# A change to a kernel

A Trainium2 kernel in raw Bass. Each change is traced through the code before it is run; then its result is given, and at the end why.

## The inputs

From the reference program:

~~~python
D_MODEL = 1024
BATCH = 1
SEQ = 128
DEPTH = 2
DEC_BATCH = 1
DEC_SEQ = 256
PAST_LEN = 128
GRID_W = 64
N_BRANCH = 4
BRANCH_W = D_MODEL // 4
POOL_GROUPS = 4
POOL_GC = BRANCH_W // POOL_GROUPS
POOL_WINDOWS = (2, 4, 8, 16)
DA_HEADS = 4
DA_HD = BRANCH_W // DA_HEADS
DA_D = DA_HD // 2
FT_GROUPS = 4
FT_GC = BRANCH_W // FT_GROUPS
MLA_HEADS = 4
MLA_NOPE = 64
MLA_ROPE = 32
MLA_V = 64
MLA_QK = MLA_NOPE + MLA_ROPE
Q_LORA = 192
KV_LORA = 128
FFN_HIDDEN = 2816
CONV_W = 3
ROPE_BASE = 10000.0
EPS = 1e-6
Q_BLOCK = 128
GATE_COLS = N_BRANCH * D_MODEL
POOL_COLS = BRANCH_W
DA_COLS = 3 * DA_HEADS * DA_HD
FT_COLS = BRANCH_W
MLA_COLS = Q_LORA + KV_LORA + MLA_ROPE
IN_COLS = GATE_COLS + POOL_COLS + DA_COLS + FT_COLS + MLA_COLS
IN_SPLITS = [GATE_COLS, GATE_COLS + POOL_COLS, GATE_COLS + POOL_COLS + DA_COLS,
             GATE_COLS + POOL_COLS + DA_COLS + FT_COLS]
kernel_name = 'hybrid_diffusion_prefix_trunk_step'
~~~

The reference program's inputs, by name, type and shape:

~~~text
x_prompt: float32 [1, 128, 1024]
x_sample: float32 [1, 256, 1024]
c: float32 [1, 1024]
c_ctx: float32 [1024]
cache_diff_k: float32 [1, 2, 128, 4, 64]
cache_diff_v: float32 [1, 2, 128, 4, 64]
cache_mla_ckv: float32 [1, 2, 128, 128]
cache_mla_krope: float32 [1, 2, 128, 32]
w_ada: float32 [2, 1024, 6144]
b_ada: float32 [2, 6144]
g_norm1: float32 [2, 1024]
g_norm2: float32 [2, 1024]
w_in: float32 [2, 1024, 5728]
pool_w: float32 [2, 4, 64, 64]
pool_scale: float32 [2, 256]
diff_qnorm: float32 [2, 32]
diff_knorm: float32 [2, 32]
diff_lambda: float32 [2, 4, 32]
diff_subln: float32 [2, 64]
mla_qa_norm: float32 [2, 192]
w_uq: float32 [2, 192, 384]
mla_kv_norm: float32 [2, 128]
w_ukv: float32 [2, 128, 512]
mla_qnorm: float32 [2, 96]
mla_knorm: float32 [2, 96]
w_branch: float32 [2, 4, 256, 1024]
w_out: float32 [2, 1024, 1024]
w_up: float32 [2, 1024, 5632]
conv_w: float32 [2, 3, 5632]
conv_b: float32 [2, 5632]
w_down: float32 [2, 2816, 1024]
~~~

## The kernel

This version passes the check below. Parts that the changes do not touch are left out, as marked.

~~~python
# ... lines 1 to 3 stand in the diff
from concourse import mybir
F32 = mybir.dt.float32
F32R = mybir.dt.float32r
ACT = mybir.ActivationFunctionType
ALU = mybir.AluOpType
AX = mybir.AxisListType.X
P = 128
D = 1024
KD = D // P
DEPTH = 2
CTX, LAT, PAST = 128, 256, 128
L0 = CTX
TOK = CTX + LAT
GRID_W = 64
HEADS = 4
HD = 64
DAD = 32
QKW = 96
NOPE, ROPE, VW = 64, 32, 64
QL, KVL = 192, 128
FFN = 2816
FB = FFN // P
EPS = 1e-6
WINDOWS = (2, 4, 8, 16)
UNIT = KD * P
SLOTS = 4
U_MIX, U_GATE, U_BR, U_OUT, U_UP, U_DN = 13, 32, 8, 8, 2 * FB, 3 * KD
G0 = U_MIX
B0 = G0 + U_GATE
O0 = B0 + U_BR
P0 = O0 + U_OUT
D0 = P0 + U_UP
UNITS = D0 + U_DN
SKIP = 7
ADA = 48
HEAD = 16
# ... lines 40 to 62 stand in the diff
SINGLE = (16, 17)
UQ_BANK, UK_BANK = (3, 2, 6, 7), (2, 6, 7, 4)
FOURIER_BANK, POOL_BANK = (5, 2, 6), (3, 7)
STEPS = 24
MIX = ["xa0", "xa1", "q0", "q1", "k0", "k1", "xc0", "xc1", "v0", "v1", "cq", "ckv", "cqr"]
PJ = {n: i for i, n in enumerate(("xa0", "xa1", "xc0", "xc1", "q0", "q1", "k0", "k1", "cq", "ckv", "cqr"))}
SPLIT_ORDER = (0, 1, 4, 5, 2, 3, 6, 7)
SQUARES = 5
BRANCH = [(d, n) for d in range(2) for n in range(3)] + [(0, 3), (1, 3)] + [(d, n) for d in range(2, KD) for n in range(4)]
BRANCH_BANK = [(0, 1, 3, 6, 2, 4, 5)[use % 7] for use in range(len(BRANCH))]
OUT_BANK = (2, 5, 4, 0)
SUM_BANK = (4, 3)
GATED = 4
MERGED_AT = [BRANCH.index((d, 3)) + 1 for d in range(KD)]
HEAD_PARAMS = 8 + 8 + ADA
PCOL, _n = {}, 0
for _name, _w in (("g1", 8), ("g2", 8), ("b_ada", ADA), ("conv_w", 3 * 2 * FB), ("conv_b", 2 * FB),
                  ("pool_scale", 2), ("qn", 1), ("kn", 1), ("subln", 1), ("one_minus_init", 1),
                  ("lam_init", 1), ("lam", 4 * DAD), ("qa_a", 1), ("qa_b", 1), ("kvn", 1),
                  ("mqn", 1), ("mkn", 1), ("w_uq_a", HEADS * QKW), ("w_uq_b", HEADS * QKW),
                  ("w_ukv", HEADS * (NOPE + VW)), ("pool_w", 2 * P)):
    PCOL[_name] = (_n, _n + _w)
    _n += _w
PW = _n
SQUARED = ("q0", "q1", "k0", "k1", "cq", "ckv", "cqr")
CCOL = {n: (i * P, (i + 1) * P) for i, n in enumerate(("ones", "ident", "ones32", "ones64"))}
# ... lines 89 to 97 left out
HALF_C, HALF_L = CTX // 2 + 1, LAT // 2 + 1
# ... lines 99 to 116 left out
def program(nc, stream, start_w, ada_w, ada_rows, start_ada, params, caches, consts, time_consts, x_in, cond,
            y_out, k_out, v_out, ckv_out, krope_out):
    ctx = ExitStack()
    with ctx:
        def tile(name, width, offset, dt=F32, parts=P):
            offset = -(-offset // 32) * 32
            return nc.alloc_sbuf_tensor_at(name, [parts, width], dt, offset=offset), offset + 4 * width
# ... lines 124 to 128 left out
        x_t, o = tile("x", KD * TOK, o)
        ahi_t, o = tile("act_hi", KD * TOK, o, F32R)
        late_t, _ = tile("gated_late", KD * TOK, o)
        alo_at = -(-o // 32) * 32
        alo_t, o = tile("act_lo", KD * TOK, o, F32R)
        raw, whi, wlo = [], [], []
        for s in range(SLOTS):
            wlo.append(tile(f"w_lo{s}", UNIT, o, F32R)[0])
            t, o = tile(f"w_raw{s}", UNIT, o)
            raw.append(t)
            t, o = tile(f"w_hi{s}", UNIT, o, F32R)
            whi.append(t)
        ada, ada_at = [], o
        for s in range(2):
            t, o = tile(f"ada{s}", UNIT, o)
            ada.append(t)
        par, o = tile("params", PW, o)
        cn, o = tile("consts", CW, o)
        ca, o = tile("cached", HC, o)
        wide_t, o = tile("wide", KD * TOK, o)
        mod_t, o = tile("mod", ADA * 2, o)
        sc1_t, o = tile("scale1", 2 * KD, o)
        sc2_t, o = tile("scale2", 2 * KD, o)
        cond_t, o = tile("cond", 2 * KD, o)
# ... lines 153 to 159 stand in the diff
        tc, o = tile("time_consts", TW, tail)
        wa_t, o = tile("window_a", 2 * PADDED, o)
        wb_t, o = tile("window_b", 2 * PADDED, o)
        rs_at = -(-max(o, top + 7 * 4 * SKIP * P) // 32) * 32
        o = rs_at
        rs_t, o = tile("rstd", 4 * (TOK + PAST), o)
        z_t, o = tile("pool_z", 3 * 2 * P, o)
        fa_t, o = tile("fourier_a", 3 * 4 * P, o)
        prep_end = o
        gate_b, o = tile("gates_b", (U_GATE - PREP_GATES) * TOK, tail)
        o = max(o, prep_end)
        first_at = o
        br_t, o = tile("branch", 8 * TOK, o)
        val_at = o
        val_t, o = tile("val", 3 * HEADS * HD, o)
        vm_t, o = tile("mla_val", 4 * HEADS * VW, o)
        att = o
        pj_t, o = tile("proj", len(PJ) * TOK, att)
        qm_t, o = tile("mla_q", HEADS * TOK, o)
        km_t, o = tile("mla_k", HEADS * TOK, o)
        kmp_t, o = tile("mla_k_past", HEADS * PAST, o)
        lamp_t = tile("lam_prod", 2 * DAD, o)[0]
        pt_t, o = tile("probs_t", 384, o)
        rt_t, rt_end = tile("rope_tmp", 2 * LAT, nc.sbuf_usable_end - 4 * 2 * LAT - 32)
        assert o <= rt_end - 4 * 2 * LAT and rt_end <= nc.sbuf_usable_end, (o, nc.sbuf_usable_end)
        brh_t, o = tile("branch_hi", 6 * TOK, att, F32R)
        brl_t, _ = tile("branch_lo", 8 * TOK, first_at, F32R)
        mhi_t, o = tile("merged_hi", KD * TOK, o, F32R)
        mlo_t, o = tile("merged_lo", KD * TOK, o, F32R)
        ms_t, ms_end = tile("merge_sum", 4 * TOK, val_at)
        assert ms_end <= att
        assert o <= nc.sbuf_usable_end, (o, nc.sbuf_usable_end)
        ghi_t, o = tile("mlp_hi", FB * TOK, top, F32R)
        glo_t, o = tile("mlp_lo", FB * TOK, o, F32R)
        heada_t, heada_end = tile("ada_head_a", (KD - HOLE_LOW) * UNIT, o)
# ... lines 195 to 201 stand in the diff
        start_raw, start_hi, start_lo = [], [], []
        o, free = top, []
        for end in (rs_at, val_at):
            while o + 4 * SKIP * P <= end:
                free.append(o)
                o += 4 * SKIP * P
            o = rs_at + 4 * TOK
        for j in range(KD):
            start_raw.append(tile(f"start_raw{j}", SKIP * P, free[2 * j])[0])
            start_lo.append(tile(f"start_lo{j}", SKIP * P, free[2 * j], F32R)[0])
            start_hi.append(tile(f"start_hi{j}", SKIP * P, free[2 * j + 1], F32R)[0])
        start_ada_buf = [tile("start_ada0", 2 * UNIT, ada_at)[0]]
        o = rt_end - 4 * 2 * LAT - 4 * 2 * UNIT * (START_ADA - 1)
        assert o >= val_at
        for n in range(1, START_ADA):
            t, o = tile(f"start_ada{n}", 2 * UNIT, o)
            start_ada_buf.append(t)
        assert o <= rt_end - 4 * 2 * LAT
        late = blocks(late_t)
        x, ahi, alo, wide = blocks(x_t), blocks(ahi_t), blocks(alo_t), blocks(wide_t)
        mhi, mlo, br, pj = blocks(mhi_t), blocks(mlo_t), blocks(br_t), blocks(pj_t)
        brl, brh = blocks(brl_t), blocks(brh_t)
        ghi, glo = blocks(ghi_t), blocks(glo_t)
# ... lines 225 to 234 left out
        branch_hi = [brh[:, SPLIT_ORDER.index(b)] if b < 6 else ahi[:, b] for b in range(8)]
        branch_bank = [BRANCH_BANK[BRANCH.index((d, n))] for d in range(KD) for n in range(4)]
# ... lines 237 to 253 left out
        def pc(name, a=0, b=None, p0=0, p1=P):
            lo, hi = PCOL[name]
# ... lines 256 to 275 left out
        rows_read, spread_stored, spread_loaded = sem("rows_read"), sem("spread_stored"), sem("spread_loaded")
# ... lines 277 to 310 left out
        br_hi, br_lo = sem("branch_hi"), sem("branch_lo")
        br_done, gated_ready, merged_ready, mrg_hi, mrg_lo = (
            sem(n) for n in ("branch_done", "gated_ready", "merged_ready", "merged_hi", "merged_lo"))
        x1_ready, x2_ready = sem("x1_ready"), sem("x2_ready")
        tap1, conv_g, conv_v, mlp_tanh, mlp_full, mlp_hi, mlp_lo = (
            sem(n) for n in ("tap1", "conv_gate", "conv_val", "mlp_tanh", "mlp_full", "mlp_hi", "mlp_lo"))
        FROM = 1
        block = ctx.enter_context(nc.Block())
        @block.sync
        def _(sp):
            def load_ada(n):
                c = RING[n]
                sp.wait_ge(ada_done, max(RING[n - 2] + 1, HEAD) if n >= 2 else HEAD)
                sp.dma_start(ada[n % 2][:, :], ada_w[c - HEAD:c - HEAD + 1, :, :].rearrange("a p n -> (a p) n")).then_inc(ada_loaded[n % 2], 16)
            def load_norm_ada(l, n):
                c = NORM_ADA[l] + n
                sp.dma_start(norm_ada[n][:, :], ada_w[c - HEAD:c - HEAD + 1, :, :].rearrange("a p n -> (a p) n")
                             ).then_inc(norm_ada_loaded[n // 4], 16)
            def load_hole_ada(n):
                c = HOLE_ADA + n
                sp.dma_start(hole[n], ada_w[c - HEAD:c - HEAD + 1, :, :].rearrange("a p n -> (a p) n")
                             ).then_inc(hole_ada_loaded[n // 4], 16)
            def load_rows(b):
# ... lines 334 to 340 stand in the diff
                c0, c1 = h * KD // 2 * TOK, (h + 1) * KD // 2 * TOK
                sp.dma_start(x_t[:, c0:c1], x_in[:, c0:c1]).then_inc(x_loaded[h], 16)
            sp.dma_start(par[:, 0:HEAD_PARAMS], params[0:1, :, 0:HEAD_PARAMS].rearrange("a p n -> (a p) n")
                         ).then_inc(head_par_loaded, 16)
            for j in range(KD):
                if j >= START_ADA:
                    sp.wait_ge(ada_done, 2 * (j - START_ADA + 1))
                sp.dma_start(start_ada_buf[j % START_ADA][:, :], start_ada[j:j + 1, :, :].rearrange("a p n -> (a p) n")
                             ).then_inc(start_ada_loaded[j % START_ADA], 16)
                sp.dma_start(start_raw[j][:, :], start_w[j:j + 1, :, :].rearrange("a p n -> (a p) n")
                             ).then_inc(start_w_loaded[j], 16)
            for l in range(DEPTH):
                def load_unit(u, i=0):
                    n = l * UNITS + i * SLOTS + u - SKIP
                    if n >= SLOTS:
                        sp.wait_ge(unit_done, FROM + SKIP + n - SLOTS + 1)
                    sp.dma_start(raw[n % SLOTS][:, :],
                                 stream[n:n + 1, :, :].rearrange("a p n -> (a p) n")
                                 ).then_inc(raw_loaded[n % SLOTS], 16)
                def load_params(c0, c1, done):
                    sp.dma_start(par[:, c0:c1], params[l:l + 1, :, c0:c1].rearrange("a p n -> (a p) n")).then_inc(done, 16)
                if l == 0:
                    for u in range(SKIP, SKIP + SLOTS):
                        load_unit(u)
                load_params(HEAD_PARAMS, PW, par_loaded)
                sp.dma_start(ca[:, :], caches[l:l + 1, :, :].rearrange("a p n -> (a p) n")).then_inc(par_loaded, 16)
# ... lines 367 to 377 stand in the diff
                        for t in range(2):
                            sp.dma_start(cond_rows[t, :, :].rearrange("k p -> p k"), conds[:, :, t]).then_inc(spread_stored, 16)
                sp.dma_start(tc[:, :], time_consts).then_inc(tc_loaded, 16)
                first_step = G0 + PREP_GATES
                for u in range(SLOTS if l else SKIP + SLOTS, first_step + SLOTS):
                    load_unit(u)
                    if l == 0 and u - SLOTS in MIX_ADA:
# ... lines 385 to 391 stand in the diff
                            load_ada(ring)
                            ring += 1
                    load_unit(first_step + SLOTS + i)
                for u in range(first_step + SLOTS + STEPS, O0 + SLOTS):
                    load_unit(u)
                sp.wait_ge(gated_ready, FROM + (l + 1) * KD * 4)
                for n in range(4):
                    load_norm_ada(l, n)
                for u in range(O0 + SLOTS, P0 + SLOTS):
                    load_unit(u)
                    if u - O0 - SLOTS in (1, 2, 3, 4):
# ... lines 403 to 419 stand in the diff
                                     ).then_inc(head_par_loaded, 16)
                if l < DEPTH - 1:
                    for n, u in enumerate(range(D0 + SLOTS, UNITS + SLOTS)):
                        load_unit(u)
                        if n == 1:
# ... lines 425 to 432 stand in the diff
            for k0, k1 in ((0, 6), (6, 7), (7, 8)):
                sp.wait_ge(x2_ready, FROM + (DEPTH - 1) * KD + k1)
                sp.dma_start(y_out[:, k0 * TOK:k1 * TOK], x_t[:, k0 * TOK:k1 * TOK]).then_inc(y_stored, 16)
            sp.wait_ge(y_stored, 48)
            sp.wait_ge(stored, 16 * 4 * DEPTH)
        @block.gpsimd
        def _(pool):
            nc.gpsimd.memset(small[:, 0:1], EPS).then_inc(eps_ready, 1)
            own = Links(pool, pool_own)
            for l in range(DEPTH):
                def sum_squares(n):
                    at = (l * 2 + n - 1) * SQUARES
                    pool.wait_ge(sq_ready, at + 2)
                    own(nc.gpsimd.tensor_tensor(wide[:, 0:2, :], wide[:, 0:2, :], wide[:, 2:4, :], ALU.add))
                    pool.wait_ge(sq_ready, at + 3)
                    own(nc.gpsimd.tensor_tensor(wide[:, 4, :], wide[:, 4, :], wide[:, 5, :], ALU.add))
                    own.wait(1)
                    own(nc.gpsimd.tensor_tensor(wide[:, 0, :], wide[:, 0, :], wide[:, 1, :], ALU.add))
                    own.wait()
                    nc.gpsimd.tensor_tensor(wide[:, 0, :], wide[:, 0, :], wide[:, 4, :], ALU.add).then_inc(sq_summed, 1)
                if l > 0:
                    sum_squares(0)
                G, pieces = nc.gpsimd, ((PAD, 0, CTX), (2 * PAD + CTX, L0, LAT))
# ... lines 456 to 476 left out
                for rows, w in ((dn, win_b), (up, win_a)):
                    for c, t, n in pieces:
                        own(G.tensor_tensor(w[rows, :, c:c + n], w[rows, :, c:c + n], counts[rows, :, t:t + n], ALU.mult))
# ... lines 480 to 490 left out
                for i, (rows, w) in enumerate(((dn, win_b), (up, win_a))):
                    for c, t, n in pieces:
                        G.tensor_tensor(zz[rows, 0:2, t:t + n], w[rows, :, c:c + n], src[rows, :, t:t + n], ALU.subtract
# ... lines 494 to 496 left out
                for b in range(2):
                    pool.wait_ge(fourier_read, l * 2 + b + 1)
                    even, odd, out = waves[b][:, 0, :], waves[b][:, 1, :], br[:, 4 + b, :]
                    for c, t, n in ((0, 0, CTX), (HALF_C, L0, LAT)):
# ... lines 501 to 515 left out
        def _(act):
# ... lines 517 to 532 left out
            for l in range(DEPTH):
# ... lines 534 to 575 left out
                for u in range(U_MIX):
# ... lines 577 to 585 left out
                    if name in PJ:
                        rows = QKW if name == "cqr" else P
                        b = u if u < (3 if l else SKIP) else u % 2
                        A(pj[0:rows, PJ[name], :], bank[b][0:rows, 0:TOK], ACT.Copy).then_inc(mix_out, 1)
# ... lines 590 to 593 left out
                    if name in SQUARED:
                        i, rows = SQUARED.index(name), NOPE if name == "cqr" else P
                        act.wait_ge(mix_out, l * U_MIX + u + 1)
                        A(wide[0:rows, i, :], pj[0:rows, PJ[name], :], ACT.Square).then_inc(psq, 1)
# ... lines 598 to 720 left out
                for i in range(FB // 2):
                    for j in range(2):
                        u = P0 + 2 * j
                        p = l * FB + i * 2 + j
# ... lines 725 to 727 left out
                        act.wait_ge(mlp_lo, FROM + l * FB + i * 2 + j)
                        for m in range(2):
                            col = i * 4 + 2 * j + m
                            A(f[:, m, :], bank[2 * j + m][:, 0:TOK], ACT.Identity,
                              scale=pc("conv_w", 2 * FB + col, 2 * FB + col + 1),
# ... lines 733 to 754 left out
        def _(dve):
# ... lines 756 to 779 left out
            for l in range(DEPTH):
# ... lines 781 to 787 left out
                def modulation(at, q):
                    b, c0 = mod_bank(at, q)
                    k0, t0 = 8 * CHUNK[q], LAT if q == 4 else 0
                    dve.wait_ge(ada_done, ADA_AT[at, q, KD - 1] + 1)
                    own.wait()
                    V.transpose(rt_t[:, t0:t0 + KD * STRIP], bank[b][:, c0:c0 + KD * STRIP]).then_inc(mod_read, 1)
                    dve.wait_ge(mod_read, FROM + READ_AT[at, q] + 1)
                    ins = V.tensor_tensor(mod[:, k0:k0 + KD, :], turned_mod[:, t0 // STRIP:t0 // STRIP + KD, 0:2],
                                          pc("b_ada", k0, k0 + KD).unsqueeze(2).to_broadcast([P, KD, 2]), ALU.add)
                    if q == 5:
                        ins.then_inc(gate2_ready, 1)
                    else:
                        own(ins)
                def row_products(o0, o1):
                    for o in range(o0, o1):
                        b, t = o // 2, o % 2
                        q, e = ROWS[b]
                        if o == 0:
                            dve.wait_ge(spread_loaded, 32)
                        if t == 0:
                            dve.wait_ge(rows_loaded[b % 2], 16 * (b // 2 + 1))
                        at = 8 * CHUNK[q] + e
                        if o > 0:
                            dve.wait_ge(rows_read, o)
                        V.scalar_tensor_tensor(prod_t[:, :], ada[b % 2][:, :], 1.0, spread[:, t, :], ALU.mult, ALU.mult,
# ... lines 813 to 819 stand in the diff
                        ins.then_inc(shift_ready, 1)
                    else:
                        own(ins)
                def scales(out, k0, gain):
                    own.wait()
                    own(V.scalar_tensor_tensor(out, mod[:, k0:k0 + KD, :], 1.0,
                                               pc(gain).unsqueeze(2).to_broadcast([P, KD, 2]), ALU.add, ALU.mult))
                def norm(n):
                    scale, shift = (sc1, mod[:, 0:8, :]) if n == 0 else (sc2, mod[:, 24:32, :])
                    own.wait()
                    dve.wait_ge(rstd_ready, l * 2 + n + 1)
                    for k in range(KD + 1):
                        if k < KD:
                            for a, b, c in RANGES:
                                ins = V.scalar_tensor_tensor(wide[:, k, a:b], x[:, k, a:b], scale[:, k, c:c + 1],
                                                             rsn[:, a:b], ALU.mult, ALU.mult)
                            ins.then_inc(norm_full, 1)
                        if k == 1 and n == 0 and l > 0:
                            dve.wait_ge(ada_done, HOLE_ADA + HOLE_LOW)
                        if k >= 1:
                            dve.wait_ge(norm_hi, (l * 2 + n) * KD + k)
                            for a, b, c in RANGES:
                                ins = V.scalar_tensor_tensor(alo[:, k - 1, a:b], wide[:, k - 1, a:b], shift[:, k - 1, c:c + 1],
# ... lines 843 to 848 left out
                def start_norm(j):
# ... lines 850 to 859 left out
                    V.tensor_tensor(mod[:, j:2 * KD:KD, :], turned_block[:, :, 0:2],
                                    pc("b_ada", 0, 2 * KD)[:, j:2 * KD:KD].unsqueeze(2).to_broadcast([P, 2, 2]), ALU.add
# ... lines 862 to 883 left out
                else:
                    dve.wait_ge(shift_ready, l)
                    norm(0)
                    modulation(l, 3)
# ... lines 888 to 899 left out
                for u in range(1 if l else SKIP + 1, U_MIX):
# ... lines 901 to 903 left out
                    if u == U_MIX - 2:
                        for i, (name, gain) in enumerate((("q0", "qn"), ("q1", "qn"), ("k0", "kn"), ("k1", "kn"))):
# ... lines 906 to 908 left out
                    if u == U_MIX - 1:
                        for i, (n0, n1) in enumerate((("q0", "q1"), ("k0", "k1"))):
# ... lines 911 to 916 left out
                            own(V.tensor_tensor(tmp, tmp, cc("sin").unsqueeze(1).to_broadcast([P, 2, LAT]), ALU.mult))
                            own(V.tensor_tensor(xs, xs, cc("cos").unsqueeze(1).to_broadcast([P, 2, LAT]), ALU.mult))
                            own.wait()
                            V.tensor_tensor(xs, xs, tmp, ALU.add).then_inc(da_roped, 1)
                if l == 0:
                    dve.wait_ge(da_roped, FROM + 2)
                    modulation(0, 2)
# ... lines 924 to 955 left out
                def rope(i):
# ... lines 957 to 966 left out
                    own(V.tensor_tensor(tmp, tmp, cc("sin", NOPE, QKW).unsqueeze(1).to_broadcast([ROPE, 2, LAT]), ALU.mult))
                    own(V.tensor_tensor(xs, xs, cc("cos", NOPE, QKW).unsqueeze(1).to_broadcast([ROPE, 2, LAT]), ALU.mult))
# ... lines 969 to 1001 left out
                for i in range(STEPS):
# ... lines 1003 to 1036 left out
                    if i in MOD_STEP[l]:
                        dve.wait_ge(mla_roped, FROM + (l + 1) * 4)
                        modulation(l, MOD_STEP[l][i])
# ... lines 1040 to 1052 left out
                    else:
                        dve.wait_ge(unit_done, FROM + l * UNITS + B0 + d + 1)
                    if d >= GATED:
                        dve.wait_ge(merged_ready, l * KD + d - GATED + 1)
                    V.scalar_tensor_tensor(gated[d % GATED][:, n, :], gates[n * KD + d], 1.0,
                                           bank[branch_bank[4 * d + n]][:, 0:TOK],
                                           ALU.add, ALU.mult).then_inc(gated_ready, 1)
                    if n == 3 and 1 <= d < KD - 1:
                        split(B0 + d + 2)
                        if d == KD - 2:
                            split(O0 + 1)
                        if 2 <= d < KD - 2:
                            merged_low(d - 2)
                split(O0 + 2)
                for d in range(KD - 4, KD):
                    merged_low(d)
                def residual(d, b, gate0, done):
                    for a, e, c in RANGES:
                        ins = V.scalar_tensor_tensor(x[:, d, a:e], bank[b][:, a:e], mod[:, gate0 + d, c:c + 1], x[:, d, a:e],
                                                     ALU.mult, ALU.add)
                    ins.then_inc(done, 1)
                for d in range(KD):
                    dve.wait_ge(unit_done, FROM + l * UNITS + O0 + d + 1)
                    residual(d, OUT_BANK[d % 4], 16, x1_ready)
# ... lines 1077 to 1083 stand in the diff
                modulation(l, 5)
                for i in range(FB // 2):
                    for j in range(2):
                        u = P0 + 2 * j
                        p = l * FB + i * 2 + j
                        f = ftmp[:, j]
                        split(u + 3, i)
                        for m in range(2):
                            dve.wait_ge(tap1, 2 * p + m + 1)
                            b = bank[2 * j + m]
                            col = i * 4 + 2 * j + m
                            before, behind = pc("conv_w", col, col + 1), pc("conv_w", 4 * FB + col, 4 * FB + col + 1)
                            for a, e, _ in RANGES:
                                own(V.scalar_tensor_tensor(f[:, m, a + 1:e], b[:, a:e - 1], before, f[:, m, a + 1:e],
                                                           ALU.mult, ALU.add))
                            own.wait()
                            for a, e, _ in RANGES:
                                ins = V.scalar_tensor_tensor(f[:, m, a:e - 1], b[:, a + 1:e], behind, f[:, m, a:e - 1],
                                                             ALU.mult, ALU.add)
                            ins.then_inc((conv_g, conv_v)[m], 1)
                        dve.wait_ge(mlp_tanh, p + 1)
                        own(V.scalar_tensor_tensor(f[:, 2, :], f[:, 2, :], 1.0, f[:, 0, :], ALU.add, ALU.mult))
                        own.wait()
                        dve.wait_ge(conv_v, FROM + p + 2)
                        V.scalar_tensor_tensor(f[:, 3, :], f[:, 2, :], 0.5, f[:, 1, :], ALU.mult, ALU.mult).then_inc(mlp_full, 1)
                        split(u + 4, i)
                        dve.wait_ge(mlp_hi, p + 1)
# ... lines 1111 to 1131 stand in the diff
                    dve.wait_ge(unit_done, FROM + l * UNITS + D0 + 3 * d + 3)
                    residual(d, d % 4, 40, x2_ready)
# ... lines 1134 to 1139 stand in the diff
            T = nc.tensor
            def modulate(w, c):
                at, q, k = ADA_ORDER[c]
                b, c0 = mod_bank(at, q)
                n = 2 * P
                for strip in range(4):
                    p0 = STRIP * strip
                    ins = T.matmul(bank[b][p0:p0 + STRIP, c0:c0 + n], conds[:, k, :], w[:, strip * n:(strip + 1) * n],
                                   start=k == 0, stop=k == KD - 1)
                ins.then_inc(ada_done, 1)
            def ring_ada(c0, c1):
                for c in range(c0, c1):
                    at, q, k = ADA_ORDER[c]
                    n = RING.index(c)
                    if k == 0:
                        pe.wait_ge(mod_read, FROM + READ_AT[at, q])
                    pe.wait_ge(ada_loaded[n % 2], 16 * (n // 2 + 1))
                    modulate(ada[n % 2], c)
            def norm_units(l):
                pe.wait_ge(mod_read, FROM + READ_AT[l, 5])
                for n in range(KD):
                    if n % 4 == 0:
                        pe.wait_ge(norm_ada_loaded[n // 4], 64 * (l + 1))
                    modulate(norm_ada[n], NORM_ADA[l] + n)
            def hole_units():
                pe.wait_ge(mod_read, FROM + READ_AT[1, 3])
# ... lines 1166 to 1170 left out
            for l in range(DEPTH):
# ... lines 1172 to 1175 left out
                def dense(out, u, ws, hi, lo, first=True, last=True):
                    s = (l * UNITS + u - SKIP) % SLOTS
                    n = len(ws)
                    for k, w in enumerate(ws):
                        T.matmul(out, wb[s][0][:, w, :], hi[k], start=first and k == 0, stop=False)
                        T.matmul(out, wb[s][0][:, w, :], lo[k], start=False, stop=False)
                        ins = T.matmul(out, wb[s][1][:, w, :], hi[k], start=False, stop=last and k == n - 1)
# ... lines 1183 to 1257 left out
                def values(u):
# ... lines 1259 to 1261 left out
                    for t, c0 in enumerate(TILES):
# ... lines 1263 to 1273 left out
                for u in range(3 if l else SKIP, U_MIX):
# ... lines 1275 to 1291 left out
                    if l == 0 and MIX[u] != "v1" and u + (MIX[u] == "v0") in MIX_ADA:
                        c = HEAD + 2 * MIX_ADA.index(u + (MIX[u] == "v0"))
                        ring_ada(c, c + 2)
# ... lines 1295 to 1303 left out
                pe.wait_ge(mod_read, FROM + READ_AT[l, 3] + l)
# ... lines 1305 to 1362 left out
                for t, c0 in enumerate(TILES):
# ... lines 1364 to 1394 left out
                def pair_scores(i):
# ... lines 1396 to 1399 left out
                    rows = [slice(r * DAD, (r + 1) * DAD) for r in range(4)]
                    qs = [pj[r, PJ["q0"] + b, q0:q0 + P] for r in rows]
                    for r in range(4):
                        keys = pj[rows[r], PJ["k0"] + b, 0:CTX] if qt == 0 else pj[rows[r], PJ["k0"] + b, L0:TOK]
                        ins = T.matmul(bank[SCORE_BANK[r]][:, 0:CTX if qt == 0 else LAT], qs[r], keys, start=True, stop=True)
                    if qt:
                        for r in range(4):
                            ins = T.matmul(bank[SCORE_BANK[r]][:, LAT:LAT + PAST], qs[r], ca[rows[r], b * PAST:(b + 1) * PAST],
                                           start=True, stop=True)
                    ins.then_inc(scores_done, 2)
                def scores(i):
# ... lines 1411 to 1415 left out
                    else:
                        T.matmul(out[:, 0:LAT], q, km[0:QKW, h, L0:TOK], start=True, stop=True)
                        ins = T.matmul(out[:, LAT:LAT + PAST], q, kmp[0:QKW, h, :], start=True, stop=True)
# ... lines 1419 to 1426 left out
                def weigh(i):
# ... lines 1428 to 1432 left out
                    for k, t in enumerate(blocks_of):
# ... lines 1434 to 1444 left out
                for i in range(STEPS):
                    if i == 12:
                        pe.wait_ge(uk_normed, (l + 1) * 5)
                    if i == 16:
                        pe.wait_ge(mla_roped, FROM + (l + 1) * 4)
                    if i in SINGLE:
                        pe.wait_ge(exp_done, l * STEPS + i)
                        scores(i)
                    elif i >= 12 and i % 2 == 0:
                        pe.wait_ge(exp_done, l * STEPS + i)
                        if i == 18:
                            pe.wait_ge(subrs, (l + 1) * 2)
                        scores(i)
                        scores(i + 1)
                    elif i % 2 == 0:
                        pair_scores(i)
                    if i == 2:
                        pe.wait_ge(fourier_read, (l + 1) * 2)
                    if i >= 2:
                        turn(i - 2)
                    if i == 16:
                        pe.wait_ge(subsq, l + 1)
                        for b in range(2):
                            T.matmul(bank[(6, 3)[b]][:, 0:TOK], cc("ones64"), wide[:, b, :], start=True, stop=True).then_inc(subss, 1)
# ... lines 1469 to 1478 stand in the diff
                    if use >= 7:
                        pe.wait_ge(gated_ready, FROM + l * KD * 4 + use - 6)
                    else:
                        semaphore, count = ((gate_ready, (l + 1) * U_GATE), (gate_ready, (l + 1) * U_GATE),
                                            (exp_done, (l + 1) * STEPS), (subrs, (l + 1) * 2),
                                            (exp_done, (l + 1) * STEPS), (turned_out, FROM + (l + 1) * STEPS),
                                            (av_out, FROM + (l + 1) * 6))[use]
                        pe.wait_ge(semaphore, count)
                    pe.wait_ge(br_lo, l * 8 + (2, 6, 4, 8)[n])
                    ins = dense(bank[branch_bank[4 * d + n]][:, 0:TOK], B0 + d, (2 * n, 2 * n + 1),
                                branch_hi[2 * n:2 * n + 2], [brl[:, 2 * n, :], brl[:, 2 * n + 1, :]])
                    ins.then_inc(br_done if n < 3 else unit_done, 1)
                for d, n in BRANCH:
                    if n == 0:
                        unit_ready(B0 + d)
                    branch(d, n)
                    if (d, n) == (0, 0):
                        turn(STEPS - 1)
                    if (d, n) == (0, 2):
                        weigh(STEPS - 1)
                MH = [mhi[:, k, :] for k in range(KD)]
                ML = [mlo[:, k, :] for k in range(KD)]
                pe.wait_ge(gated_ready, FROM + (l + 1) * KD * 4 - 4)
# ... lines 1502 to 1514 left out
                for i in range(U_UP // SLOTS - 1):
                    for j in range(SLOTS):
                        unit_ready(P0 + SLOTS + j, i)
                        pe.wait_ge((conv_g, conv_v)[j % 2], FROM + l * FB + i * 2 + 2 + j // 2)
                        dense(bank[j][:, 0:TOK], P0 + j, range(KD), HI, LO).then_inc(unit_done, 1)
                for i in range(2):
                    for d in range(4):
                        pe.wait_ge(x2_ready, FROM + l * KD + i * (d + 1))
                        for q in range(3):
# ... lines 1524 to 1526 left out
                            n = min(KD, FB - k0)
                            pe.wait_ge(mlp_lo, FROM + 1 + l * FB + k0 + n)
                            dense(bank[d][:, 0:TOK], u, range(n), [ghi[:, k0 + k, :] for k in range(n)],
                                  [glo[:, k0 + k, :] for k in range(n)], first=q == 0, last=q == 2).then_inc(unit_done, 1)
def _constants():
    import numpy as np
# ... lines 1533 to 1546 left out
    t = np.arange(LAT)
    for name, fn in (("cos", np.cos), ("sin", np.sin)):
        rows = fn((t // GRID_W).astype(f)[None, :] * inv[:, None])
        cols = fn((t % GRID_W).astype(f)[None, :] * inv[:, None])
        s = -1 if name == "sin" else 1
        put(name, np.tile(np.concatenate([s * rows, rows, s * cols, cols]), (4, 1)))
    tc = np.zeros((P, TW), f)
    for n_tok, t0, f0 in ((CTX, 0, TF_C), (LAT, L0, TF_L)):
        tt = np.arange(n_tok)
        tiles = n_tok // P
        for g, w in enumerate(WINDOWS):
# ... lines 1558 to 1561 left out
        for q, m in enumerate((np.cos(ang) * s, -np.sin(ang) * s)):
# ... lines 1563 to 1567 left out
def kernel(**inputs):
    import numpy as np
    import concourse.bacc as bacc
    from concourse.bass_utils import run_bass_kernel_spmd
# ... lines 1572 to 1577 left out
    ada = np.zeros((len(ADA_ORDER), P, UNIT), f)
    par = np.zeros((DEPTH, P, PW), f)
    cache = np.zeros((DEPTH, P, HC), f)
    for l in range(DEPTH):
# ... lines 1582 to 1584 left out
        last = np.zeros((D, P), f)
        last[:, 0:NOPE] = ml[:, P:QL]
        last[:, NOPE:QKW] = ml[:, QL + KVL:]
        mix = np.concatenate([xa, qkv[:, 0:4 * P], xc, qkv[:, 4 * P:], ml[:, 0:P], ml[:, QL:QL + KVL], last], axis=1)
        s = stream[l * UNITS:(l + 1) * UNITS]
        s[0:G0] = units(mix, U_MIX)
        v = MIX.index("v0")
# ... lines 1592 to 1595 left out
        up = units(w["w_up"][l], 2 * FB)
        s[P0:D0:2], s[P0 + 1:D0:2] = up[:FB], up[FB:]
        dn = w["w_down"][l].reshape(FB, P, KD, P).transpose(2, 1, 0, 3)
# ... lines 1599 to 1602 left out
        for c, (at, q, k) in enumerate(ADA_ORDER):
            if at == l:
                ada[c] = m[CHUNK[q], k]
        def put(name, a):
            a = np.asarray(a)
            par[l, :a.shape[0], PCOL[name][0]:PCOL[name][0] + a.shape[1]] = a
        put("g1", w["g_norm1"][l].reshape(KD, P).T)
        put("g2", w["g_norm2"][l].reshape(KD, P).T)
        put("b_ada", w["b_ada"][l].reshape(ADA, P).T)
        put("conv_w", w["conv_w"][l].reshape(3, 2, FB, P).transpose(3, 0, 2, 1).reshape(P, -1))
        put("conv_b", w["conv_b"][l].reshape(2, FB, P).transpose(2, 1, 0).reshape(P, -1))
# ... lines 1614 to 1629 left out
        for b in range(2):
            for q in range(2):
                c = PCOL["pool_w"][0] + b * P + q * HD
# ... lines 1633 to 1638 left out
    ada_rows = np.stack([m[CHUNK[q], e] for q, e in ROWS])
# ... lines 1640 to 1644 left out
    x_in[:, :, L0:] = w["x_sample"][0].reshape(LAT, KD, P).transpose(2, 1, 0)
    cond = np.stack([w["c_ctx"].reshape(KD, P).T, w["c"][0].reshape(KD, P).T], axis=2).reshape(P, 2 * KD)
    cn, tc = _constants()
    arrays = {"stream": np.ascontiguousarray(stream[SKIP:]), "start_w": np.ascontiguousarray(start_w),
              "ada_w": np.ascontiguousarray(ada[HEAD:]), "ada_rows": np.ascontiguousarray(ada_rows), "start_ada": np.ascontiguousarray(start_ada), "params": par, "caches": cache, "consts": cn, "time_consts": tc,
# ... lines 1650 to 1659 left out
    y_sample = y[:, :, L0:].transpose(2, 1, 0).reshape(1, LAT, D)
# ... lines 1661 to 1665 left out
~~~

## The check

Each version is built for the chip and then run in the instruction-level simulator with its race detector on. The run must end, and the outputs must be finite and agree with the reference within bounds. A version can fail by a data race, a semaphore race, a deadlock, NaN or inf, wrong values, a read of memory that it has not written, or a refusal by the build. The simulator fills memory that was never written with NaN and refuses most reads of bytes that still belong to an earlier tile. The race detector takes semaphore waits and drains, with what follows from them, as order. Queue order serves between TensorE's matmuls and transposes, except in the row-tile case below; on another engine it does not order a compute instruction's write after an earlier compute instruction's read, whatever the distance. It also counts as data races, when nothing orders them, two engines on one PSUM bank and 32-partition quadrant, reads included; two matmuls from different row tiles of one tiling mode into one bank and quadrant; and two Pool instructions in which different Q7 cores both read or both write the same 16 partitions, the cores being counted from each operand's start partition. A wait on an engine's compute instruction covers its earlier compute instructions. Most reads of SBUF or PSUM bytes last written under another tensor's name are refused, padding included.

## Change 1, to the kernel above

~~~diff
--- before.py
+++ after.py
@@ -1,3 +1,4 @@
+import itertools
 import math
 from contextlib import ExitStack
 import concourse.bass as bass
@@ -40,23 +41,24 @@
 START_ADA = 6
 WARM = 11
 CHUNK = (1, 0, 2, 3, 4, 5)
-ADA_ORDER = [(0, q, k) for q in range(6) for k in range(KD)] + [(1, q, k) for q in range(3, 6) for k in range(KD)]
+ADA_ORDER = [(0, q, k) for q in range(6) for k in range(KD)] + [(1, q, k) for q in (3, 5) for k in range(KD)]
 ADA_AT = {unit: c for c, unit in enumerate(ADA_ORDER)}
-READ_AT = {pair: n for n, pair in enumerate([(0, q) for q in range(6)] + [(1, q) for q in range(3, 6)])}
-ATTN_ADA = (HEAD + KD, 56)
+READ_AT = {pair: n for n, pair in enumerate([(0, q) for q in range(6)] + [(1, q) for q in (3, 5)])}
+ATTN_ADA = HEAD + KD
 MIX_ADA = (7, 9, 10, 12)
-NORM_ADA = (40, 64)
+NORM_ADA = (40, 56)
 HOLE_ADA = 48
-RING = [*range(16, 40), *range(56, 64)]
-ADA_STEP = ([0] * 12 + [2, 0, 2, 2, 0, 2, 0, 2, 0, 2, 2, 2], [0] * 12 + [2, 0, 2, 0, 2, 0, 2, 0, 0, 0, 0, 0])
-ADA_TAIL = (0, 0)
+RING = range(16, 40)
+STEPS_ALL = 24
+ADA_STEP = ([0] * 12 + [2, 0, 2, 2, 0, 2, 0, 2, 0, 2, 2, 2], [0] * STEPS_ALL)
 MOD_STEP = ({18: 3}, {})
-ROWS = [(q, e) for q in range(3) for e in range(KD)]
+ROW_CHUNKS = (0, 1, 2, 4)
+ROWS = [(q, e) for q in ROW_CHUNKS for e in range(KD)]
 ROW_OPS = 2 * len(ROWS)
-UP_ROWS = 2 * (FB // 2)
-DOWN_ROWS = [UP_ROWS + n for n in (4, 8, 11, 14, 17, 20, 23, 26)]
+UP_ROWS = [1 + (p % 3 == 2) for p in range(FB)]
+DOWN_ROWS = [1, 1, 2, 1, 2, 2] + [1, 1, 2] * 5 + [2, 2, 2]
+ROWS_AFTER = list(itertools.accumulate(UP_ROWS + DOWN_ROWS))
 HOLE_LOW = 3
-ROW_LOADS = (0, 1, 3, 5, 7, 9, 11, 13, 14, 16, 18, 20)
 STRIP = 32
 PREP_GATES = 8
 SCORE_BANK = (2, 3, 6, 7)
@@ -153,7 +155,6 @@
         conds_t, o = tile("cond_silu", STRIP * KD, o)
         condx_t, o = tile("cond_raw", 2 * KD, o)
         sm, o = tile("small", 24, o)
-        bias_t, o = tile("bias_next", KD * 3, o)
         top = o
         gate_a, o = tile("gates_a", PREP_GATES * TOK, top)
         tail = o
@@ -195,7 +196,8 @@
         headb_t, _ = tile("ada_head_b", HOLE_LOW * UNIT, alo_at)
         spread_t, spread_end = tile("cond_spread", 2 * D, heada_end)
         prod_t, prod_end = tile("row_products", D, spread_end)
-        assert prod_end <= rt_end - 4 * 2 * LAT
+        bias_t, bias_end = tile("bias_next", ADA, prod_end)
+        assert bias_end <= rt_end - 4 * 2 * LAT
         norm_ada = [tile(f"ada_norm{n}", UNIT, top + 4 * UNIT * a)[0] for n, a in enumerate((0, 1, 2, 3, 4, 5, 8, 9))]
         ft_t, o = tile("mlp_tmp", 2 * 4 * TOK, o)
         assert o <= nc.sbuf_usable_end, (o, nc.sbuf_usable_end)
@@ -334,7 +336,12 @@
                 if b >= 2:
                     sp.wait_ge(rows_read, 2 * (b - 1))
                 sp.dma_start(ada[b % 2][:, :], ada_rows[b:b + 1, :, :].rearrange("a p n -> (a p) n")).then_inc(rows_loaded[b % 2], 16)
-            ring = 0
+            def load_rows_behind(o):
+                nonlocal row
+                while row < len(ROWS) and 2 * (row - 1) <= o:
+                    load_rows(row)
+                    row += 1
+            ring, row = 0, 0
             sp.dma_start(cond_t[:, :], cond).then_inc(cond_loaded, 16)
             sp.dma_start(cn[:, 0:P], consts[:, 0:P]).then_inc(ones_loaded, 16)
             for h in range(2):
@@ -367,11 +374,10 @@
                 if l == 0:
                     sp.dma_start(cn[:, P:CW], consts[:, P:CW]).then_inc(consts_loaded, 16)
                 sp.wait_ge(x2_ready, FROM + l * KD)
-                if l > 0:
-                    sp.wait_ge(rows_read, ROW_OPS)
-                load_ada(ring)
-                load_ada(ring + 1)
-                ring += 2
+                if l == 0:
+                    load_ada(ring)
+                    load_ada(ring + 1)
+                    ring += 2
                 if l == 0:
                     sp.wait_ge(unit_done, FROM + SKIP)
                     with nc.allow_non_contiguous_dma(reason="2048 numbers, once"):
@@ -385,7 +391,7 @@
                         load_ada(ring)
                         load_ada(ring + 1)
                         ring += 2
-                last = RING.index(ATTN_ADA[l]) + sum(ADA_STEP[l]) + ADA_TAIL[l]
+                last = len(RING)
                 for i in range(STEPS):
                     for _ in range(ADA_STEP[l][i]):
                         if ring < last:
@@ -403,17 +409,16 @@
                         load_norm_ada(l, u - O0 - 1)
                 if l < DEPTH - 1:
                     sp.wait_ge(ada_done, RING[ring - 1] + 1)
-                    load_rows(0)
-                    load_rows(1)
+                    load_rows_behind(0)
                     sp.wait_ge(spread_stored, 32)
                     sp.dma_start(spread_t[:, :], cond_rows.rearrange("t k p -> (t k p)").unsqueeze(0).to_broadcast([P, 2 * D])
                                  ).then_inc(spread_loaded, 16)
-                    sp.dma_start(bias_t[:, :], params[l + 1, :, PCOL["b_ada"][0]:PCOL["b_ada"][0] + 3 * KD]).then_inc(spread_loaded, 16)
+                    sp.dma_start(bias_t[:, :], params[l + 1, :, PCOL["b_ada"][0]:PCOL["b_ada"][1]]).then_inc(spread_loaded, 16)
                 for i in range(U_UP // SLOTS):
                     for j in range(SLOTS):
                         load_unit(P0 + SLOTS + j, i)
                     if l < DEPTH - 1 and i >= 1:
-                        load_rows(i + 1)
+                        load_rows_behind(ROWS_AFTER[2 * i - 1])
                     if l < DEPTH - 1 and i == 1:
                         sp.wait_ge(gate2_ready, l + 1)
                         sp.dma_start(par[:, 0:HEAD_PARAMS], params[l + 1:l + 2, :, 0:HEAD_PARAMS].rearrange("a p n -> (a p) n")
@@ -425,8 +430,7 @@
                             sp.wait_ge(mlp_lo, FROM + 1 + (l + 1) * FB)
                         if 2 <= n < 2 + KD:
                             load_hole_ada(n - 2)
-                        if n in ROW_LOADS:
-                            load_rows(UP_ROWS // 2 + 1 + ROW_LOADS.index(n))
+                        load_rows_behind(ROWS_AFTER[FB - 1 + n])
                 else:
                     for u in range(D0 + SLOTS, UNITS):
                         load_unit(u)
@@ -813,7 +817,7 @@
                                                accum_out=mod[:, at, t:t + 1]).then_inc(rows_read, 1)
                 def row_bias(q):
                     k0 = 8 * CHUNK[q]
-                    dve.wait_ge(rows_read, 2 * KD * (q + 1))
+                    dve.wait_ge(rows_read, 2 * KD * (ROW_CHUNKS.index(q) + 1))
                     ins = V.tensor_tensor(mod[:, k0:k0 + KD, :], mod[:, k0:k0 + KD, :],
                                           bias_t[:, k0:k0 + KD].unsqueeze(2).to_broadcast([P, KD, 2]), ALU.add)
                     if q == 1:
@@ -1077,7 +1081,8 @@
                     if d < KD - 1:
                         split(O0 + d + 3)
                     if d == 0:
-                        modulation(l, 4)
+                        if l == 0:
+                            modulation(l, 4)
                         scales(sc2, 32, "g2")
                 split(P0 + 2)
                 norm(1)
@@ -1111,21 +1116,18 @@
                         low(glo[:, i * 2 + j, :], f[:, 3, :],
                             ghi[:, i * 2 + j, :]).then_inc(mlp_lo, 1)
                         if l < DEPTH - 1:
-                            row_products(i * 2 + j, i * 2 + j + 1)
+                            row_products(ROWS_AFTER[i * 2 + j] - UP_ROWS[i * 2 + j], ROWS_AFTER[i * 2 + j])
                 if l < DEPTH - 1:
                     dve.wait_ge(head_par_loaded, 16 * l + 32)
                     row_bias(0)
                     scales(sc1, 8, "g1")
                 dve.wait_ge(gate2_ready, l + 1)
-                rows = UP_ROWS
                 for d in range(KD):
                     for u in range(3 * d, 3 * d + 3):
                         if u + 3 < U_DN:
                             split(D0 + u + 3)
                         if l < DEPTH - 1:
-                            more = DOWN_ROWS[d] if u == 3 * d + 2 else rows + 1
-                            row_products(rows, more)
-                            rows = more
+                            row_products(ROWS_AFTER[FB + u] - DOWN_ROWS[u], ROWS_AFTER[FB + u])
                     if d == KD - 1 and l < DEPTH - 1:
                         split(UNITS)
                         split(UNITS + 1)
@@ -1134,6 +1136,7 @@
                 if l < DEPTH - 1:
                     row_bias(1)
                     row_bias(2)
+                    row_bias(4)
                     split(UNITS + 2)
         @block.tensor
         def _(pe):
@@ -1469,10 +1472,9 @@
                     gate(PREP_GATES + i)
                     if i >= 3 and i % 2 == 1:
                         weigh(i - 2)
-                    c = ATTN_ADA[l] + sum(ADA_STEP[l][:i])
-                    ring_ada(c, c + ADA_STEP[l][i])
-                c = ATTN_ADA[l] + sum(ADA_STEP[l])
-                ring_ada(c, c + ADA_TAIL[l])
+                    if l == 0:
+                        c = ATTN_ADA + sum(ADA_STEP[l][:i])
+                        ring_ada(c, c + ADA_STEP[l][i])
                 turn(STEPS - 2)
                 def branch(d, n):
                     use = BRANCH.index((d, n))
~~~

### Trace

1. Hunks in order.
- Import of `itertools`.
- Constants: `ADA_ORDER` loses (1,4). `READ_AT`, `NORM_ADA`, `RING`, `ATTN_ADA` and `ADA_STEP` follow. `ROWS` gains q=4, `UP_ROWS` becomes a list, `DOWN_ROWS` now lists rows per step, and `ROWS_AFTER` is new.
- `bias_t` leaves the area below `top`, grows from 24 to 48 columns and moves behind `prod_t`.
- SP: `load_rows_behind`; layer 1 drops two ring loads and `wait_ge(rows_read, ROW_OPS)`; the bias DMA gets 48 columns; row loads are re-timed.
- DVE: `row_bias` threshold, no `modulation(1, 4)`, new row schedule, `row_bias(4)`.
- PE: `ring_ada` in attention only for layer 0.

2. Unit indices. Layer 0 holds 0..47, (1,3) is 48..55 and (1,5) is 56..63. `HOLE_ADA = 48` and `NORM_ADA = (40, 56)` agree. `RING` is 16..39, 24 entries. PE consumes 8 through `MIX_ADA` (16..23), then `ATTN_ADA` = 24 with step sum 16 (24..39). SP loads 2, then 8 at u = 11, 13, 14, 16, then the last 14, capped by `last = 24`. Every load has a consumer. In layer 1 neither side touches the ring, so the counts match.

3. `ada_done` and `mod_read`. Layer 1 adds 8 hole units and 8 norm units, so the total is 64. `modulation(1, 5)` waits for `ADA_AT[1,5,7] + 1` = 64, which is reached. `READ_AT` gives (1,3)=6 and (1,5)=7. With `FROM` = 1, `modulation(1,3)` waits 8 and `modulation(1,5)` waits 9, one transpose each, so no count is left behind by the removed call. PE's `READ_AT[l, 3] + l` wait is 8 for l=1, as before.

4. Does `norm_units(1)` now start too early? It waits for `mod_read` 8, already met when `modulation(1,3)` was read, whereas it used to follow the (1,4) read, after `residual(0)`. The lines of `mod_bank` and the place of the call are left out. If the call stands after output units, those units need merged data from every branch product, so DVE's gating reads of the branch banks are already ordered. An `OUT_BANK` result takes 384 columns and a modulation 256, over the 512 of a bank, so q=5 would overlap a live output if the two shared a bank. The printed lines show no collision; this stays a residual risk.

5. Row counts. `UP_ROWS` has 22 entries, with 2 at p = 2, 5, 8, 11, 14, 17, 20: sum 29. `DOWN_ROWS` is 9 + 20 + 6 = 35 over 6 + 15 + 3 = 24 entries. 29 + 35 = 64 = `ROW_OPS` for 32 rows. The DVE's last call is `ROWS_AFTER[45]` = 64. `row_bias` waits are 16, 32, 48 and 64, all reachable. The largest index on SP is 22 - 1 + 23 = 44, value 62; `2 * (row - 1) <= 62` admits row 31, so every row is loaded.

6. Can SP and DVE lock in the up phase? `load_rows_behind(0)` loads rows 0 and 1. At iteration i SP first needs unit P0+4i+3 done. DVE splits that unit at p=2i, after the products of p=2i-1. Those need row floor((A[2i-1]-1)/2), while SP iteration i-1 left rows up to 1+floor(A[2i-3]/2).
- i=2: A[3]=5 needs row 2; o = A[1] = 2 gave row 2.
- General: two consecutive `UP_ROWS` sum to 2 or 3, and for 3 the need is floor((a+2)/2) = 1+floor(a/2), exactly met.
- End: A[19]=26 gives row 14; A[21]=29 needs row 14.
SP's own waits reach at most A[2i-1], which DVE attains with splits of units up to P0+4i+2, already loaded. No cycle.

7. Down phase. At n, SP waits for unit D0+n, whose split is at DVE step n-3, then admits rows up to 1+floor(A[21+n]/2). DVE step u needs floor((A[22+u]-1)/2); with at most 2 added this is floor((a+1)/2), which n=u supplies. SP at n=u waits for products through step u-1; these need unit D0+u+2 loaded, which happened at n=u-2. For unit D0+12 PE needs `x2_ready` for d=0, given after step 2. At u=23 the last row, 31, is needed, and SP n=22 already admits it (A[43] = 60). No cycle.

8. Slot reuse in `ada`. Row b waits `rows_read` 2(b-1), exactly both products of row b-2. Rows 0 and 1 follow `ada_done` 40, after PE's last ring read. The Trainium skill warns about two DMAs sharing a semaphore in flight; rows b and b+2 on one semaphore are separated by that read wait.

9. Where is `bias_t`? From `top`: hi and lo MLP 67584 bytes, `heada` 20480 to 88064, spread 8192 to 96256, products 4096 to 100352, bias 192 to 100544. The attention chain: `gates_b` ends at 49152, branch 61440, `val` and `mla_val` 68608, `proj` 85504, `mla_q` 91648, `mla_k` 97792, `mla_k_past` 99840, `probs_t` 101376. That last end already passed its assertion against `rope_tmp`, so 100544 passes too. `top` itself falls. The `gates_b` end assumes `prep_end` is not greater, which the small preparation tiles suggest; a later `att` would only make that side of the assertion stricter.

10. Is the bias DMA ordered after the earlier tenants? `mlo` runs from 90112 to 102400, so bias lies in its block 6. The last load before it, u = P0+3, waits `unit_done` FROM+P0: all output units are complete, and with them PE's reads of `mlo`; `probs_t` was read earlier still. No race. The DMA covers all 48 columns and `spread_loaded` 32 precedes the first product, hence each `row_bias`. Column 32:40 is in range.

11. Can layer 1 overwrite bias before `row_bias(1)`, (2), (4)? These follow the last residual, so SP may already be past `x2_ready` FROM+8. SP then writes `par`, `ca` and `tc`, which starts at top+12288, far below 100352. Hole tiles end at 88064. The overlapping `probs_t` is written in attention, which needs layer 1's norm, computed by DVE after those additions. The wait that was dropped, `rows_read ROW_OPS`, guarded ring loads that no longer exist; for the rest, `x2_ready` of d=7 covers all products, which DVE issued earlier. Closed.

12. Is `mod[:, 32:40]` free in layer 0? Its reader is `scales(sc2, 32, "g2")`, before `norm(1)`, whose `own.wait()` finishes it. Products 48..63 write it in the down phase. `row_bias(4)` waits for 64, and its `own(ins)` is met by `own.wait()` before layer 1's `scales`. The bias is layer 1's, from `params[l + 1]`. `ada_rows` is built from `m[CHUNK[q], e]`, so q=4 picks chunk 4, though which layer's `m` is left out. The products use the same conditions as q=0..2. Values agree.

13. Python scope: `nonlocal row` binds the enclosing `ring, row = 0, 0`, set before the first call. Nothing printed still uses `ADA_TAIL` or `ROW_LOADS`.

14. Weighing. No printed line gives a fault. The riskiest new access is `row_bias` reading the moved `bias_t` after `x2_ready` is complete; it closes because `probs_t`, its next tenant, depends on layer 1's norm. The weaker `norm_units(1)` wait rests partly on omitted lines. The forecast is a pass.

Verdict before the run: it passes the check (chance of passing: 86 in 100).

### Result

The version passed the check. It also gave the right result on a Trainium2 chip.

## Why change 1 passed

A near version deadlocked:

~~~text
DeadlockException: Deadlock detected!
simulate(): machine quiescent with 29 timeline(s) still parked — deadlock:
  core 0 I-10283: parked on SemWait { wait: SyncWait { sync_type: semaphore, id: 164, ant_name: Some("norm_lo"), wait_mode: sem_ge_imm, wait_value: Some(17), wait_reg: None }, receive_overhead_ns: 12 }
  core 0 I-2050: parked on SemWait { wait: SyncWait { sync_type: semaphore, id: 162, ant_name: Some("norm_full"), wait_mode: sem_ge_imm, wait_value: Some(17), wait_reg: None }, receive_overhead_ns: 8 }
[cut]
~~~

From that version to this one:

~~~diff
--- before.py
+++ after.py
@@ -57,5 +57,5 @@
 ROW_OPS = 2 * len(ROWS)
 UP_ROWS = [1 + (p % 3 == 2) for p in range(FB)]
-DOWN_ROWS = [1, 1, 2, 1, 2, 2] + [1, 1, 2] * 5 + [1, 2, 2]
+DOWN_ROWS = [1, 1, 2, 1, 2, 2] + [1, 1, 2] * 5 + [2, 2, 2]
 ROWS_AFTER = list(itertools.accumulate(UP_ROWS + DOWN_ROWS))
 HOLE_LOW = 3
~~~

The easiest place to break is the row schedule. `ROWS` now holds 4 × 8 = 32 rows, so `ROW_OPS` is 64, and `row_bias(4)` waits for `rows_read` at 2·8·(3+1) = 64. `UP_ROWS` sums to 29. `DOWN_ROWS` sums to 9 + 20 + 6 = 35, with its tail `[2, 2, 2]`. The DVE therefore issues exactly 64 products, each adding 1.

The near version ends with `[1, 2, 2]`. It sums to 34, so only 63 products are issued and `rows_read` stops at 63. SP still loads all 32 rows: its last call, `ROWS_AFTER[44]`, is 61 there and still admits row 31. What is missing is that row's second product. The DVE likely stays parked in `row_bias(4)`; its own line is not in the printed part of the message. Layer 1's `norm(0)` is then never issued. Its first block would raise `norm_full` past 16, and the message shows waits for 17 on `norm_full` and, downstream, `norm_lo`.

The deciding rule comes from the code: the products issued must equal the largest `rows_read` count waited for. The removed `modulation(1, 4)` is matched by PE issuing no (1,4) units, and the moved `bias_t` is loaded before the first product through `spread_loaded` 32.

The trace in hindsight. The forecast was right. Step 5 decided it: 29 + 35 = 64, against waits of 16, 32, 48 and 64; the near run confirms how tight this is. Recounts of steps 6, 7, 9 and 10 hold.

Step 11 is false where it says "SP then writes `par`, `ca` and `tc`": `load_params(HEAD_PARAMS, PW, par_loaded)` and the `ca` load stand before `sp.wait_ge(x2_ready, FROM + l * KD)`; of the three, only `tc` follows it.

Step 4 rested on the omitted `mod_bank` and the unseen place of `norm_units(1)`; step 9 guessed at `prep_end`; step 12 left open which layer's `m` fills `ada_rows`. The pass settles these for the simulator, and the chip's right result supports the values.

To carry over. When per-step work counts become a hand-written list, sum the list and compare it with the largest semaphore count waited for. Check separately that the loader's own index reaches the last row.
